# A change to a kernel

A Trainium2 kernel in raw Bass. Each change is traced through the code before it is run; then its result is given, and at the end why.

## The inputs

From the reference program:

~~~python
D_MODEL = 1024
BATCH = 1
SEQ = 512
DEPTH = 1
CTX_LEN = 256
GRID_W = 64
FOURIER_W = 512
FOURIER_GROUPS = 8
RWKV_W = D_MODEL - FOURIER_W
HEAD = 64
N_HEADS = RWKV_W // HEAD
N_DIR = 2
DECAY_RANK = 64
ICLR_RANK = 64
GATE_RANK = 128
D_FF = 2816
RWKV_PROJ_W = 3 * RWKV_W + N_DIR * DECAY_RANK + N_DIR * ICLR_RANK + GATE_RANK
PROJ_W = FOURIER_W + RWKV_PROJ_W
NORM_EPS = 1e-6
GN_EPS = 64e-5
KK_EPS = 1e-12
N_HEADS_2 = 8
HEAD_DIM = 64
D_ATT = N_HEADS_2 * HEAD_DIM
WIN_ROWS_MAX = 8
WIN_COLS = 16
D_CONV = 512
CONV_WIDTH = 31
N_GROUPS = 4
EXPERTS_PER_GROUP = 8
N_EXPERTS = N_GROUPS * EXPERTS_PER_GROUP
TOP_K_IN_GROUP = 2
D_EXPERT = 512
MOE_BLOCK = 128
NEG_INF = -1e30
Q0 = 0
K0 = Q0 + D_ATT
V0 = K0 + D_ATT
GLU0 = V0 + D_ATT
GA0 = GLU0 + 2 * D_CONV
GB0 = GA0 + D_MODEL
D_IN = GB0 + D_MODEL
_drawn_inputs = setup_inputs
def setup_inputs(seed=0):
    out = dict(first_inputs(seed))
    for name, value in second_inputs(seed + 1).items():
        if name != "x":
            out[name + "_2"] = value
    return out
def setup_inputs(seed=0):
    import zlib
    import numpy as np
    out = dict(_drawn_inputs(seed))
    spreads = {}
    factors = {'ctx': 3.136,
     'c_ctx': 5.579,
     'norm1_g': 2.714,
     'norm2_g': 3.098,
     'decay_w2': 8.0,
     'iclr_a2': 5.759,
     'k_k': 8.0,
     'k_a': 5.389,
     'gn_g': 8.0,
     'gn_b': 8.0,
     'fourier_g': 4.579,
     'ffn_conv_b': 6.745,
     'ctx_2': 3.907,
     'b_mod_2': 6.845,
     'norm_mix_2': 8.0,
     'rpb_2': 8.0,
     'conv_b_2': 8.0,
     'conv_ln_g_2': 8.0,
     'conv_ln_b_2': 8.0,
     'norm_ffn_2': 4.977,
     'b_router_group_2': 8.0,
     'b_router_expert_2': 8.0,
     'final_norm_2': 2.832}
    for name, (base, spread) in spreads.items():
        noise = np.random.default_rng([zlib.crc32(name.encode()), seed]).standard_normal(out[name].shape)
        drawn = base * np.exp(spread * noise) if base else spread * noise
        out[name] = jnp.asarray(drawn.astype(out[name].dtype))
    for name, factor in factors.items():
        out[name] = (out[name] * factor).astype(out[name].dtype)
    return out
~~~

## The kernel

This version passes the check below. Parts that the changes do not touch are left out, as marked.

~~~python
import collections
import itertools
import numpy as np
import concourse.bass as bass
import concourse.mybir as mybir
from concourse.alu_op_type import AluOpType as ALU
ACT = mybir.ActivationFunctionType
F32 = mybir.dt.float32
I32 = mybir.dt.int32
U32 = mybir.dt.uint32
AX = mybir.AxisListType.X
ADD, SUB, MUL, MAX = ALU.add, ALU.subtract, ALU.mult, ALU.max
P = 128
D, KD = 1024, 8
# ... lines 15 to 23 left out
N_EXP, N_GRP, PER_GRP, D_EXP = 32, 4, 8, 512
# ... lines 25 to 29 left out
N_COLS = N_TURN + OVER_TURNS
# ... lines 31 to 37 left out
WORDS = 57048
MOD_FIRST = [0, 4, 1, 5, 2, 6, 3, 7]
FIRST_ORDER = [*range(8, 16), *range(4, 8), 16, 17, 18]
# ... lines 41 to 43 left out
    at, out = 0, {}
# ... lines 45 to 91 left out
        of, at = p[:, None] % BLOCK + (0, 16, 48)[y], np.arange(SPAN)[None] + (0, 8, 32)[y]
# ... lines 93 to 109 left out
    half = SEQ // 2 + 1
# ... lines 111 to 176 left out
class Core:
    def __init__(self, nc, d, out):
        self.nc, self.d, self.out = nc, d, out
        self.mem = nc.alloc_sbuf_tensor("mem", [P, WORDS], F32)
        self.psum = nc.alloc_psum_tensor("psum", [P, 4096], F32)
        self.bank = [self.psum[:, 512 * i:512 * i + 512] for i in range(8)]
        self.vec = self.mem[:, 0:N_COL]
        self.const = self.mem[:, N_COL:N_COL + N_CONST]
        at = N_COL + N_CONST
# ... lines 186 to 191 left out
        self.ring_at = at
# ... lines 193 to 203 left out
    def sem(self, name):
        s = self.named.pop(name, None) or self.nc.alloc_semaphore(name)
        self.live.append(s)
        return s
# ... lines 208 to 216 left out
    def at(self, words, n):
        assert self.free_at + words + n <= WORDS, (self.free_at + words + n)
        return self.mem[:, self.free_at + words:self.free_at + words + n]
# ... lines 220 to 229 left out
    def frees(self, numbers, sem, per=1):
# ... lines 231 to 235 left out
    def send_weights(self, sp, upto=None):
# ... lines 237 to 250 left out
    for kt in range(KD):
# ... lines 252 to 265 left out
        last = pe.matmul(bank[g:g + 32, :], k.c("pick", 31 - j // 4, 32), x, start=j < 4, stop=j >= len(pieces) - 4, skip_group_check=True)
# ... lines 267 to 269 left out
        last = pe.matmul(bank[:, at + 16 * q:at + 16 * q + 8], rows[:, P * q:P * q + P], k.c("by_piece", 0, 8),
                         start=True, stop=True, skip_group_check=True)
# ... lines 272 to 287 left out
class Applied:
    def __init__(self, k, name, src, dst, parts, gain, shift, after=None):
        self.src, self.dst, self.parts, self.gain, self.shift, self.after = src, dst, parts, gain, shift, after
        self.done = k.sem(name + "_applied")
    def apply_tile(self, act, kt):
        for i, (a, n) in enumerate(self.parts):
            act.activation(self.dst[:, kt, a:a + n], self.src[:, kt, a:a + n], ACT.Identity, bias=self.shift(kt, i),
                           scale=self.gain(kt, i)).then_inc(self.done, 1)
    def apply(self, act):
        for kt in range(KD):
# ... lines 298 to 303 left out
def start_part(k, x, work, gains, early_places, norm):
# ... lines 305 to 307 left out
    at = work + KD * ALL
# ... lines 309 to 343 left out
        for kt in range(KD):
# ... lines 345 to 394 left out
        for kt in range(KD):
# ... lines 396 to 419 left out
    def vector(dve):
# ... lines 421 to 424 left out
        for b in range(4):
# ... lines 426 to 428 left out
            shift, scale = slice(2 * b, 2 * b + 2), slice(8 + 2 * b, 10 + 2 * b)
# ... lines 430 to 432 left out
            dve.tensor_tensor(mod[:, shift], two_by_t(turned[:, 8 * b:8 * b + 4]), by_t(k.v("ada_b", 2 * b, 2), 2), ADD).then_inc(s["shift"], 1)
            dve.wait_ge(s["scale"], b + 1)
            dve.wait_ge(s["shift"], b + 1)
            dve.tensor_tensor(gains[:, shift], mod[:, scale], by_t(k.v("norm1_g", 2 * b, 2), 2), MUL).then_inc(s["gains"], 1)
# ... lines 437 to 440 left out
class Norm:
    def __init__(self, k, name, work, stat, spread, tiles=KD, second=None, stat2=None):
        self.k, self.tiles, self.second = k, tiles, second
# ... lines 444 to 447 left out
        self.sq, self.summed, self.rooted, self.inverted, self.spread_done = (k.sem(f"{name}_{x}") for x in (
            "squared", "summed", "rooted", "inverted", "spread"))
    def square(self, act, m, src):
        if m >= 2:
            act.wait_ge(self.summed, m - 1)
# ... lines 453 to 457 left out
    def sum(self, pe, m):
        pe.wait_ge(self.sq, m + 1)
        for n, bank in enumerate((self.stat, self.stat2) if self.second else (self.stat,)):
# ... lines 461 to 463 left out
        last.then_inc(self.summed, 1)
    def take_root(self, act):
        act.wait_ge(self.summed, self.tiles)
        act.activation(self.root, self.stat[:, 0:P], ACT.Sqrt, bias=self.k.v("eps_norm"), scale=1.0 / (self.tiles * P)).then_inc(self.rooted, 1)
# ... lines 468 to 482 left out
def first_projection_stage(k, start, scan, norm, h, u, pad_rkv, convs, decay_loads, mod_places, A, R, K, B, r, kf, kk, vf, bonus_v, chunk_decay, wd, ad, late_weights,
# ... lines 484 to 486 left out
    order, tiles = FIRST_ORDER, len(FIRST_ORDER)
# ... lines 488 to 518 left out
    with nc.Block("first_projection") as block:
        @block.sync
        def _(sp):
            start.sync(sp)
            k.send_weights(sp, k.number("w_in", order[4]))
            sp.wait_ge(s["summed"], 2)
# ... lines 525 to 541 left out
        def _(pe):
            def part_of_tile(i, kts):
# ... lines 544 to 549 left out
                if kts[-1] == KD - 1:
                    last.then_inc(s["summed"], 1)
            def tile(i, m):
# ... lines 553 to 563 left out
                last.then_inc(s["summed"], 1)
# ... lines 565 to 631 left out
            pe.wait_ge(s["copied"], tiles)
# ... lines 633 to 660 left out
        def _(act):
# ... lines 662 to 677 left out
            for i, m in enumerate(order):
                act.wait_ge(s["summed"], i + 1)
# ... lines 680 to 723 left out
        def _(dve):
# ... lines 725 to 731 left out
            slots = 0
# ... lines 733 to 757 left out
            dve.wait_ge(s["summed"], tiles)
# ... lines 759 to 813 left out
        last = eng.tensor_tensor(x[:, 0:j, j:32], x[:, 0:j, j:32], part, ADD).then_inc(step, 1)
    return last
ScanPart = collections.namedtuple("ScanPart", "sync gpsimd tensor scalar vector")
def scan_part(k, A, R, K, B, vf, Y, chunk_decay, work, after_v, before_y, r_at, r_dram, r_stored, mixed_dram, mixed_at, loads):
# ... lines 818 to 826 left out
    S, tmp_p = pair(work[:, 10240:10752], 8), work[:, 10752:11008]
# ... lines 828 to 831 left out
    of = lambda x, q, h: x[:, q // 4, 4 * h + q % 4]
# ... lines 833 to 847 left out
    over = lambda x, n=8: x.rearrange("p (q t) -> p q t", q=1).broadcast_to([x.shape[0], n, x.shape[1]])
# ... lines 849 to 867 left out
    half = lambda i, x: k.psum[:, 512 + 1024 * i:1536 + 1024 * i].rearrange("p (g x t) -> p g x t", g=8, x=2)[:, :, x]
# ... lines 869 to 872 left out
    def blocks_out(queue, c, hs=(0, 1)):
# ... lines 874 to 877 left out
    def inverse_in(queue, c, hs=(0, 1)):
# ... lines 879 to 959 left out
    def tensor(pe, first):
        def lower(c, bank, pieces=both):
# ... lines 962 to 966 left out
        def columns_v(i):
# ... lines 968 to 973 left out
            else:
                pe.wait_ge(s["n"], 1 + first_banks.index(bank))
# ... lines 976 to 984 left out
        def own_keys(p, beside=None):
            if p == 0:
                pe.wait_ge(s["n"], 1 + first_banks.index(G1))
# ... lines 988 to 1266 left out
    def vector(dve, first):
        def take_n(c, bank):
# ... lines 1269 to 1271 left out
            dve.tensor_tensor(lower_of(c), eight(bank[:, :]), over(k.c("scan_l", 0, 64)), MUL).then_inc(s["n"], 1)
        def take_ka(p):
# ... lines 1274 to 1276 left out
            dve.tensor_tensor(Mka, eight(G1[:, :]), over(k.c("scan_a", 0, 64)), MUL).then_inc(s["ka"], 1)
        def take_mr(p, i):
# ... lines 1279 to 1284 left out
            dve.tensor_tensor(Mr[p % 2][:, i], half(i, 1), over(k.c("scan_r", 0, 64)), MUL).then_inc(s["mr"], 1)
# ... lines 1286 to 1290 left out
        def take_corner(p, bank):
            dve.wait_ge(s["e_mm"], p + 1)
            dve.tensor_tensor(E, eight(bank[:, 0:256]), over(eye_right), ADD).then_inc(s["e"], 1)
# ... lines 1294 to 1301 left out
        dve.tensor_copy(TT[:, :, 32:64], over(eye_right)).then_inc(s["tt"], 1)
# ... lines 1303 to 1348 left out
class Residual:
    def __init__(self, k, name, per, tiles_of, rhs, gate, x, dst, banks=(0, 1, 2, 3), norm=None):
        self.k, self.per, self.tiles_of, self.rhs, self.gate, self.x, self.dst = k, per, tiles_of, rhs, gate, x, dst
        self.banks, self.norm = [k.bank[b] for b in banks], norm
        self.summed, self.done = k.sem(name + "_summed"), k.sem(name + "_done")
    def product(self, pe, m):
# ... lines 1355 to 1358 left out
        for g, cols in pieces:
# ... lines 1360 to 1363 left out
            if g != pieces[-1][0]:
                last.then_inc(self.summed, 1)
        last.then_inc(self.summed, 1)
    def addition(self, dve, m):
        dve.wait_ge(self.summed, self.per * (m + 1))
# ... lines 1369 to 1519 left out
class SevenSquare:
    N, COLS, PAIRS = KD // 2, SEQ // 2, KD // 2
    def __init__(self, k, name, rhs, gate, x, dst, banks, s_places, t_places, v_kept):
# ... lines 1523 to 1526 left out
        self.s1, self.s2, self.s4 = ([s.rearrange("p (k m) -> p k m", k=n) for s in places] for places in s_places)
# ... lines 1528 to 1739 left out
        before = self.joined, 2 * (self.OWN - 1) * m + 2 * (i - 2) + 2 - row
# ... lines 1741 to 1868 left out
class SecondMod:
# ... lines 1870 to 1879 left out
    def rows_by_product(self, pe, g):
# ... lines 1881 to 1891 left out
        for kt in range(KD):
            r = slice(32 * (kt % 4), 32 * (kt % 4) + 32)
# ... lines 1894 to 1906 left out
    def add(self, dve):
# ... lines 1908 to 1916 left out
        gain = k.small[:, 24:40].rearrange("p (k t) -> p k t", t=2)
        dve.tensor_tensor(gain, mod[:, 8:16], by_t(k.v("norm_mix", 0, 8), 8), MUL).then_inc(self.added, 1)
        dve.wait_ge(self.added, 3)
        dve.tensor_tensor(k.small[:, 40:48], gain[:, :, 0], k.v("final_g", 0, 8), MUL).then_inc(self.added, 1)
class LateMod:
    def __init__(self, k, acc, rows, banks, buffers):
        self.k, self.acc, self.rows, self.sums, self.turned_to = k, acc, rows, *banks
        self.buffers = buffers
        self.acc_done, self.mm, self.rows_done, self.turned, self.added, self.step = (
            k.sem("late_mod_" + n) for n in ("acc", "mm", "rows", "turned", "added", "step"))
# ... lines 1927 to 1935 left out
        for kt in range(KD):
# ... lines 1937 to 1955 left out
def mix_out_stage(k, Y, bonus_v, gate_in, g2, gated, mixed, work, mixed_spread, quarters_of, gate, x, x_loads, x1, norm, gains, mod, s_places, t_places, v_kept):
# ... lines 1957 to 1961 left out
    s = {n: k.sem("mix_out_" + n) for n in ("sq", "var_mm", "root", "inverse", "spread", "scaled", "based",
                                            "gate_mm", "gate", "fourier", "done", "gains", "x_in", "cleared")}
    left, right = slice(0, 256), slice(256, 512)
    banks = ([k.bank[4 + p][:, left] for p in range(4)], [k.bank[5][:, right], k.bank[6][:, right], k.bank[7][:, right], k.bank[7][:, left]],
             k.bank[2][:, left], k.bank[3][:, left])
    r = SevenSquare(k, "w_out", quarters_of, gate, lambda m, half: x(m)[:, half], x1, banks, s_places, t_places, v_kept)
    pairs = range(r.PAIRS)
    with nc.Block("mix_out") as block:
# ... lines 1970 to 1982 left out
        def _(pe):
            def gate_product(ct):
                pe.matmul(k.bank[4 + ct][:, :], g2[:, P * ct:P * ct + P], gate_in, start=True, stop=True).then_inc(s["gate_mm"], 1)
# ... lines 1986 to 2035 left out
        def _(act):
# ... lines 2037 to 2040 left out
            for ct in range(KC):
# ... lines 2042 to 2044 left out
                act.wait_ge(s["gate_mm"], ct + 1)
# ... lines 2046 to 2084 left out
OutputPart = collections.namedtuple("OutputPart", "sync tensor scalar vector summed root_turned logits gate_row normed")
def w_o_part(k, mix, gate, x, x4, norm, gains, shift, expert_gate, gate_row, w_router, work, r_root, experts, y_zeroed):
    r = Residual(k, "w_o", 1, halves(k, "w_o"), mix, gate, lambda m: x[:, m], x4)
    s = {n: k.sem("w_o_" + n) for n in ("router", "gains", "shifted", "shift_sum", "router_gained", "shift_mm", "bias", "diagonal", "gate_mm", "gate_row",
# ... lines 2089 to 2093 left out
    gate_bank, logit_bank, turned, root_bank = k.bank[7], k.bank[5], k.bank[6], k.bank[7]
    bias = k.v("router_b", 0, 36)
    def sync(sp):
        k.send_weights(sp)
        sp.dma_start(w_router.rearrange("p k n -> p (k n)"), k.d["w_router"]).then_inc(s["router"], 16)
# ... lines 2099 to 2106 stand in the diff
            for i in (m, m + 1):
                half = slice(64 * (i % 2), 64 * (i % 2) + 64)
                last = pe.matmul(logit_bank[half, :], w_router[:, i], x4[:, i], start=m == 0, stop=m == KD - 2, skip_group_check=True)
            if m == KD - 2:
                last.then_inc(s["logit_mm"], 1)
        def spread_gate(half):
# ... lines 2113 to 2118 left out
            last.then_inc(s["gate_mm"], 1)
# ... lines 2120 to 2145 left out
    def scalar(act):
        warm_root(k, act)
        for m in range(KD):
            if m in (2, 3):
                act.wait_ge(s["gate_mm"], m - 1)
# ... lines 2151 to 2154 left out
    def vector(dve):
        each = lambda x: x.rearrange("p (k n) -> p k n", n=1).broadcast_to([P, KD, 64])
        dve.tensor_tensor(gains, k.mod[1][:, 32:40, 0], k.v("norm_ffn", 0, 8), MUL).then_inc(s["gains"], 1)
        for kt in range(KD):
            dve.tensor_scalar(diagonal[:, kt], k.c("ident"), expert_gate(kt), None, MUL).then_inc(s["diagonal"], 1)
        dve.wait_ge(s["router"], 16)
        dve.tensor_tensor(shifted, w_router, each(shift), MUL).then_inc(s["shifted"], 1)
# ... lines 2162 to 2174 left out
    return OutputPart(sync, tensor, scalar, vector, r.summed, s["root_turned"], (turned, s["logits"]), s["gate_row"], s["normed"])
# ... lines 2176 to 2181 left out
class ContextNorm:
    def __init__(self, k, x, squares, work, bank):
        self.k, self.x, self.squares, self.bank = k, x, squares, bank
        self.root, self.inverse = k.at(work, 64), k.at(work + 64, 64)
        self.landed, self.sq, self.summed, self.rooted, self.inverted, self.spread_done, self.done = (
            k.sem("context_" + n) for n in ("landed", "squared", "summed", "rooted", "inverted", "spread", "normal"))
# ... lines 2188 to 2192 left out
    def sum(self, pe):
        for kt in range(KD):
# ... lines 2195 to 2199 left out
        last.then_inc(self.summed, 1)
    def take_root(self, act):
        act.wait_ge(self.summed, 1)
# ... lines 2203 to 2216 left out
    def modulate(self, act):
        shift, gain = self.k.mod[1], self.k.small[:, 24:40].rearrange("p (k t) -> p k t", t=2)
        act.wait_ge(self.done, 1)
        for kt in range(KD):
            act.activation(self.x[:, kt], self.x[:, kt], ACT.Identity, bias=shift[:, kt, 1:2], scale=gain[:, kt, 1:2]).then_inc(self.modulated, 1)
def ffn_stage(k, norm2, x1, gain, shift, h, hidden, up_places, down_args, mod, norm, context, proj):
    nc = k.nc
    s = {n: k.sem("ffn_" + n) for n in ("normal", "both", "total", "root1", "inverse1", "spread2")}
    apply = Applied(k, "norm2", h, h, [(0, SEQ)], gain, shift, after=s["normal"])
# ... lines 2226 to 2230 left out
    with nc.Block("ffn_up") as block:
# ... lines 2232 to 2388 left out
        def _(dve):
# ... lines 2390 to 2443 left out
            dve.wait_ge(norm.summed, KD)
# ... lines 2445 to 2454 left out
def block_one(k):
# ... lines 2456 to 2467 left out
    rows, two = slice(0, P), [(d, slice(HEAD * d, HEAD * d + HEAD)) for d in range(2)]
# ... lines 2469 to 2486 left out
    chunk_decay = k.mem[:, k.decay_at:k.decay_at + 96].rearrange("p (n q) -> p n q", q=8)
# ... lines 2488 to 2492 left out
    x_low, x_high, mixed_at = context_of(0), context_of(10240), context_of(16384)
    x = lambda m: (x_low, x_high)[m // 4][:, 2 * (m % 4):2 * (m % 4) + 2]
# ... lines 2495 to 2531 left out
class SecondProjection:
# ... lines 2533 to 2563 left out
        for half in range(2):
# ... lines 2565 to 2616 left out
        for kt in range(KD):
# ... lines 2618 to 2625 left out
        for kt in range(KD):
# ... lines 2627 to 2667 left out
        s, last = self.s, len(self.PAIRS) - 1
# ... lines 2669 to 2743 left out
    def scalar(self, act):
        k, s, last = self.k, self.s, len(self.PAIRS) - 1
        shift, gain = k.mod[1], k.small[:, 40:48]
# ... lines 2747 to 2751 left out
        for kt in range(KD):
            act.wait_ge(s["normal"], kt + 1)
            act.activation(self.h[:, kt], self.h[:, kt], ACT.Identity, bias=shift[:, kt, 0:1], scale=gain[:, kt:kt + 1]).then_inc(s["applied"], 1)
# ... lines 2755 to 2803 left out
        for kt in range(KD):
# ... lines 2805 to 2826 left out
        k, s, last = self.k, self.s, len(self.PAIRS) - 1
        for kt in range(KD):
# ... lines 2829 to 2873 left out
def attention_stage(k, q, kf, v_ctx, v_win, att, biases, sums, work_p, work_t, reload, blank, y_dram, y_zeroed):
# ... lines 2875 to 2885 left out
    heads = (slice(0, 64), slice(64, 128))
# ... lines 2887 to 3020 left out
def merge_stage(k, att, conv, gate_a, gate_b, mix, norm, mean):
    nc = k.nc
    s = {n: k.sem("merge_" + n) for n in ("summed", "a", "b", "mix", "mean_mm", "mean", "mean_spread", "centred", "scaled", "silu")}
    for g in range(2):
        k.freed[k.number("w_att", g)] = [(s["summed"], 4 * (g + 1))]
        k.freed[k.number("w_conv", g)] = [(s["summed"], 8 + 4 * (g + 1))]
    with nc.Block("merge") as block:
# ... lines 3028 to 3031 left out
        def _(pe):
            def products(n, m):
# ... lines 3034 to 3047 left out
                last.then_inc(s["summed"], 1)
# ... lines 3049 to 3080 left out
        def _(dve):
            def gate_attention(m):
                dve.wait_ge(s["summed"], m + 1)
# ... lines 3084 to 3096 left out
            for m in range(4, KD):
                gate_attention(m)
            for m in range(KD):
                dve.wait_ge(s["summed"], 8 + m + 1)
                dve.tensor_tensor(gate_b[:, m], gate_b[:, m], k.bank[m % 4][:, :], MUL).then_inc(s["b"], 1)
# ... lines 3102 to 3108 stand in the diff
    at = {"early": work, "late": work + D_EXP}
    ends = {"early": work + D_EXP, "late": 6144}
    def shaped(x, dims):
        if len(dims) == 2:
            return x.rearrange("p (a b) -> p a b", a=dims[0])
# ... lines 3114 to 3141 left out
    sel = [[k.at(at_rows + D + 512 * n + P * a, P) for a in range(4)] for n in range(2)]
    one_own = k.at(at_places, D).rearrange("p (q h n) -> p q h n", q=8, h=2)
    one_pos = k.at(at_places, D).rearrange("p (q n) -> p q n", q=8)
    of_count = k.c("quarter", 0, 224).rearrange("p (n t) -> p n t", n=32)
    halves_of_x = [x[:, 4 * (i % 2):4 * (i % 2) + 4, P * (i // 2):P * (i // 2) + P] for i in range(8)]
    x_banks = (0, 2, 3, 5)
# ... lines 3148 to 3154 stand in the diff
    def sync(sp):
# ... lines 3156 to 3162 stand in the diff
        pool.wait_ge(s["table"], 1)
        gather(pool, 1)
    def tensor(pe):
        for i in range(8):
            if i >= 4:
                pe.wait_ge(s["x_rows"], i - 3)
            for j in range(4):
                last = pe.transpose(k.bank[x_banks[i % 4]][:, P * j:P * j + P], halves_of_x[i][:, j], k.c("ident"))
            last.then_inc(s["x_turned"], 1)
        pe.wait_ge(s["rank_in"], 1)
        m = M.rearrange("p a n -> p (a n)")
        pe.matmul(ranks[:, 0:128], k.c("before"), m, start=True, stop=False, skip_group_check=True)
        pe.matmul(ranks[:, 32:64], k.c("ones"), m[:, 0:32], start=False, stop=False, skip_group_check=True)
        pe.wait_ge(s["rank_in"], 3)
        pe.matmul(ranks[:, 64:160], k.c("ones"), sums[:, 0:3].rearrange("p a n -> p (a n)"), start=False, stop=True,
                  skip_group_check=True).then_inc(s["rank"], 1)
        pe.wait_ge(s["x_rows"], 5)
# ... lines 3180 to 3192 stand in the diff
            last = pe.matmul(indices, sel[1][a], k.c("slot_value", 2 * a + 1, 1), start=a == 0, stop=a == 3, skip_group_check=True)
        last.then_inc(s["index_mm"], 1)
    def table_mm(pe):
        pe.wait_ge(s["table_in"], 4)
        for q in range(8):
            last = pe.matmul(found, one_own[:, q].rearrange("p h n -> p (h n)"), numbers[:, q], start=q == 0, stop=q == 7, skip_group_check=True)
        last.then_inc(s["table_mm"], 1)
    def over_mm(pe):
        pe.wait_ge(s["over_in"], 2)
        for q in range(8):
            last = pe.matmul(over_found, one_pos[:, q], over_numbers[:, q], start=q == 0, stop=q == 7, skip_group_check=True)
        last.then_inc(s["over_mm"], 1)
    def scalar(act):
        act.wait_ge(out.normed, 1)
        for i in range(8):
            tt, half = i // 2, slice(512 * (i % 2), 512 * (i % 2) + 512)
            act.wait_ge(s["x_turned"], i + 1)
            bank = k.bank[x_banks[i % 4]]
            ins = act.activation(tok_rows[tt][:, half], bank[:, :], ACT.Copy, scale=r_root[:, tt:tt + 1])
            if i % 2:
                ins.then_inc(s["rows"], 1)
            act.activation(halves_of_x[i], bank.rearrange("p (j n) -> p j n", j=4), ACT.Copy).then_inc(s["x_rows"], 1)
        act.wait_ge(s["step"], route_steps["group_shifted"])
        act.activation(ex, ex, ACT.Exp).then_inc(s["exped"], 1)
        act.wait_ge(s["step"], route_steps["pair_shifted"])
        act.activation(top[1], top[1], ACT.Exp).then_inc(s["exped"], 1)
    def over(x, n):
# ... lines 3220 to 3228 left out
    def step(dve, ins, wait=True):
# ... lines 3230 to 3233 left out
    def vector(dve):
        def first_max(x, n, peak, one):
            step(dve, dve.tensor_reduce(peak, x, AX, MAX))
            t = tie[:, :, 0:n]
            step(dve, dve.tensor_tensor(t, x, over(peak, n), ALU.is_equal))
# ... lines 3239 to 3241 left out
            step(dve, dve.tensor_tensor(one, t, over(least, n), ALU.is_equal))
# ... lines 3243 to 3249 left out
        step(dve, dve.tensor_tensor(L, raw, over(r_root.rearrange("p (a n) -> p a n", n=1), 36), MUL))
# ... lines 3251 to 3257 left out
        step(dve, dve.scalar_tensor_tensor(out=masked, in0=one_e[0], scalar=NEG, in1=picked, op0=MUL, op1=ADD))
        first_max(masked, 8, top[1], one_e[1])
        step(dve, dve.tensor_tensor(either, one_e[0], one_e[1], ADD))
        dve.tensor_tensor(M.rearrange("p a (g e) -> p a g e", g=4), of_group, either.rearrange("p a (g e) -> p a g e", g=1).broadcast_to([P, 4, 4, 8]),
                          MUL).then_inc(s["rank_in"], 1)
        dve.wait_ge(s["rank_in"], 1)
        step(dve, dve.tensor_tensor(sums[:, 0:4:3], M[:, 0:4:2], M[:, 1:4:2], ADD))
        dve.tensor_tensor(sums[:, 1], sums[:, 0], M[:, 2], ADD).then_inc(s["rank_in"], 1)
        dve.tensor_tensor(sums[:, 2], sums[:, 0], sums[:, 3], ADD).then_inc(s["rank_in"], 1)
# ... lines 3267 to 3270 left out
        step(dve, dve.tensor_tensor(ex, L[:, :, 0:4], over(gmax, 4), SUB), wait=False)
# ... lines 3272 to 3274 left out
        dve.wait_ge(s["rank"], 1)
        rank = ranks[:, 0:128].rearrange("p (a n) -> p a n", a=4)
        step(dve, dve.tensor_tensor(R, far, rank[:, :, 0:4], ADD))
        for n in range(2):
            for a in range(4):
                dve.tensor_tensor(sel[n][a].rearrange("p (h n) -> p h n", h=2), order, each(R[:, a, 2 * n:2 * n + 2], SUBROWS),
                                  ALU.is_equal).then_inc(s["selected"], 1)
# ... lines 3282 to 3285 left out
        dve.tensor_tensor(numbers[:, :, 0:64].rearrange("p q (t n) -> p q t n", t=2),
                          X.rearrange("p i a (t n) -> p (i a) t n", t=1).broadcast_to([P, 8, 2, 32]), value, MUL).then_inc(s["table_in"], 1)
        dve.wait_ge(s["exped"], 2)
# ... lines 3289 to 3296 left out
        dve.tensor_tensor(numbers[:, :, 64:66].rearrange("p (c t) n -> p c t n", c=2), X[:, :, :, N_EXP - 2:N_EXP], of_pair, MUL).then_inc(s["table_in"], 1)
    def index(dve):
        dve.wait_ge(s["index_mm"], 1)
        dve.tensor_scalar(table[:, 1:2, 1], indices, BLANK, float(SEQ - 1), ADD, ALU.min).then_inc(s["table"], 1)
    def places(dve):
        dve.wait_ge(s["rows_out"], 64)
        for half in range(2):
            q = slice(4 * half, 4 * half + 4)
            of_own = own[:, q].rearrange("p (q h n) -> p q h n", h=1, n=1).broadcast_to([P, 4, 2, SUBROWS])
            dve.tensor_tensor(one_own[:, q], order.rearrange("p h n -> p (h n)").rearrange("p (q h n) -> p q h n", q=1, h=2).broadcast_to([P, 4, 2, SUBROWS]), of_own,
                              ALU.is_equal).then_inc(s["table_in"], 1)
        step(dve, dve.tensor_tensor(chosen, X, all_pairs(iota), MUL), wait=False)
        step(dve, dve.tensor_reduce(chain[:, 1:33].rearrange("p (n o) -> p n o", o=1), of_count, AX, ADD))
        step(dve, dve.tensor_reduce(per_pair(expert), chosen, AX, ADD), wait=False)
# ... lines 3311 to 3314 left out
        step(dve, dve.scalar_tensor_tensor(out=own, in0=over_n, scalar=-float(SUBROWS), in1=own, op0=MUL, op1=ADD), wait=False)
# ... lines 3316 to 3318 left out
        step(dve, dve.scalar_tensor_tensor(out=place, in0=over_n, scalar=0.5, in1=place, op0=ALU.is_gt, op1=MUL))
        step(dve, dve.tensor_tensor(place, place, expert, ADD))
        step(dve, dve.scalar_tensor_tensor(out=slot, in0=place, scalar=float(SUBROWS), in1=own, op0=MUL, op1=ADD))
# ... lines 3322 to 3325 left out
        step(dve, dve.scalar_tensor_tensor(out=pos, in0=turn, scalar=-float(P), in1=pos, op0=MUL, op1=ADD), wait=False)
# ... lines 3327 to 3329 left out
        which = k.c("iota", 31, OVER + 1).rearrange("p (o n) -> p o n", n=1).broadcast_to([P, OVER + 1, 32])
# ... lines 3331 to 3334 left out
        dve.tensor_copy(k.over_i, k.over_f).then_inc(s["counted"], 1)
    def take_table(dve):
        dve.wait_ge(s["table_mm"], 1)
        of = found[:, 0:64].rearrange("p (t n h) -> p t n h", t=2, h=2)
        for h in range(2):
            rows = slice(SUBROWS * h, SUBROWS * h + SUBROWS)
            dve.tensor_scalar(table[rows, 2:4, 1], of[rows, 1, 2:4, h], BLANK, float(SEQ - 1), ADD, ALU.min).then_inc(s["table"], 1)
            dve.tensor_scalar(table[rows, 4:N_TURN, 1], of[rows, 1, 4:N_TURN, h], BLANK, None, ADD).then_inc(s["table"], 1)
            dve.tensor_scalar(table[rows, 0:N_TURN, 0], of[rows, 0, :, h], BLANK, None, ADD).then_inc(s["table"], 1)
        for h in range(2):
            rows = slice(SUBROWS * h, SUBROWS * h + SUBROWS)
            step(dve, dve.tensor_scalar(last_token[rows], found[rows, 62 + h:63 + h], BLANK, None, ADD), wait=False)
            step(dve, dve.tensor_copy(slot_weight[rows], found[rows, 64 + h:65 + h]))
        for half in range(2):
            q = slice(4 * half, 4 * half + 4)
            dve.tensor_tensor(one_pos[:, q], every(k.c("iota", 0, P), 4), each(pos[:, q], P), ALU.is_equal).then_inc(s["over_in"], 1)
    def take_over(dve):
        dve.wait_ge(s["over_mm"], 1)
# ... lines 3353 to 3367 stand in the diff
        self.stream = []
        for n in range(N_TURN):
            self.stream += [(name, n, h) for name in ("w_gate", "w_upe") for h in range(2)]
            downs = [n - 1] if 0 < n < N_TURN - 2 else [n - 1, n] if n == N_TURN - 2 else [n] if n else []
            self.stream += [("w_downe", m, h) for m in downs for h in range(2)]
        self.number = {m: i for i, m in enumerate(self.stream)}
        self.last = {name: [k.sem(f"moe_last_{name}_landed_{i}") for i in range(2)] for name in ("w_upe", "w_downe")}
        self.uses = [len(range(i, len(self.stream) - 4, self.SLOTS)) for i in range(self.SLOTS)]
    def view(self, slot, name):
        return self.slots[slot].rearrange("p (k n) -> p k n", k=4 if name == "w_downe" else KD)
    def landings(self, slot, use):
        return 16 * (use + 1) + (48 if slot < 8 and use >= 1 else 0)
    def weights(self, name, n, h):
# ... lines 3381 to 3383 left out
        slot = 2 * ("w_gate", "w_upe", "w_downe").index(name) + h
        return self.view(slot, name), self.landed[slot], self.landings(slot, self.uses[slot] + n - N_TURN)
    def load(self, sp, name, e, slot):
        src = self.d[name][bass.ds(e, 1)].rearrange("a p n -> (a p) n")
        sp.dma_start(self.slots[slot], src).then_inc(self.landed[slot], 16)
    def send(self, sp, first, end):
        for i in range(first, end):
            name, n, h = self.stream[i]
            self.wait_free(sp, i)
            self.load(sp, name, 2 * n + h, i % self.SLOTS)
    def send_quarters(self, sp):
        for turn in range(2):
            for first, name, done in ((0, "w_gate", self.gate_mm), (2, "w_upe", self.up_mm)):
                for quarter in range(4):
# ... lines 3398 to 3401 left out
                    for slot in (4 * turn + first, 4 * turn + first + 1):
                        to, n, h = self.stream[self.SLOTS + slot]
                        cols = slice(D * quarter, D * quarter + D)
                        sp.dma_start(self.slots[slot][:, cols], self.d[to][2 * n + h][:, cols]).then_inc(self.landed[slot], 16)
    def wait_free(self, sp, i):
        if i >= self.SLOTS:
            before, m, _ = self.stream[i - self.SLOTS]
            done = {"w_gate": self.gate_mm, "w_upe": self.up_mm, "w_downe": self.down_mm}[before]
            sp.wait_ge(done, m + 1)
    def send_last(self, sp):
        for before, name in ((4, "w_upe"), (2, "w_downe")):
# ... lines 3413 to 3415 left out
            for part in range(2):
                cols = slice(2 * D * part, 2 * D * part + 2 * D)
                for h, i in enumerate(ends):
                    sp.dma_start(self.slots[i % self.SLOTS][:, cols], self.d[name][N_EXP - 2 + h][:, cols]).then_inc(self.last[name][part], 16)
class Gather:
    def __init__(self, k, table, h_dram, at):
        self.table, self.h_dram = table, h_dram
        self.rows = [k.at(at + D * i, D) for i in range(2)]
        self.landed = [k.sem(f"moe_gathered_{i}") for i in range(2)]
    def send(self, pool, n):
        pool.indirect_dma_start(self.rows[n % 2], None, self.h_dram, bass.IndirectOffsetOnAxis(self.table[:, n, 1:2].bitcast(U32), 0),
                                bounds_check=SEQ - 1, oob_is_err=False).then_inc(self.landed[n % 2], 16)
def moe_stage(k, out, route, experts, gain, shift, y_zeroed, table, gather_rows, y_dram, at_rows, at_work, gate_row, weights, last_token, slot_weight, x_out, x_turned):
# ... lines 3429 to 3431 left out
    y = [k.at(at_rows + 2 * D + D * i, D) for i in range(2)]
    x = k.at(at_work, D).rearrange("p (k n) -> p k n", k=KD)
    act_g, hid = k.at(at_work + D, D_EXP), k.at(at_work + D + D_EXP, D_EXP)
    hid_t = k.at(4724, D_EXP).rearrange("p (k n) -> p k n", k=4)
    final_row, at_token, diagonal, y_last = (experts.slots[6][:, a:a + n] for a, n in ((0, D), (D, SEQ), (D + SEQ, SEQ), (2 * D, D)))
# ... lines 3437 to 3443 stand in the diff
    stored = [k.sem(f"moe_stored_{i}") for i in range(2)]
    scattered = (8, 7)
    read_back = [k.sem(f"moe_read_back_{tt}") for tt in range(4)]
    halves = (slice(0, SUBROWS), slice(SUBROWS, P))
    eight = lambda x: x.rearrange("p (k n) -> p k n", k=KD)
# ... lines 3449 to 3451 left out
    def gather(pool, n):
        pool.wait_ge(x_turned, n - 1)
        gather_rows.send(pool, n)
    def scatter(pool, n):
        pool.wait_ge(s["y"], n + 1)
        pool.indirect_dma_start(y_dram, bass.IndirectOffsetOnAxis(table[:, n, 0:1].bitcast(U32), 0), y[n % 2], None,
                                bounds_check=N_PAIR - 1, oob_is_err=False).then_inc(stored[n % 2], 16)
    def turn_x(pe, n):
# ... lines 3460 to 3462 left out
        for kt in range(KD):
            last = pe.transpose(k.bank[kt // 4][:, P * (kt % 4):P * (kt % 4) + P], rows[n % 2][:, P * kt:P * kt + P], k.c("ident"))
        last.then_inc(x_turned, 1)
    def both_experts(pe, bank, name, n, xs, tiles, cols=slice(0, 512)):
        pair = [experts.weights(name, n, h) for h in range(2)]
        in_halves = n == LAST and name == "w_upe"
# ... lines 3469 to 3482 stand in the diff
    def gate_up(pe, n):
# ... lines 3484 to 3495 stand in the diff
            pe.wait_ge(s["hid_t"], n)
        for kt in range(4):
            last = pe.transpose(k.bank[4][:, P * kt:P * kt + P], hid[:, kt:D_EXP:4], k.c("ident"))
        last.then_inc(s["h_turned"], 1)
    def down(pe, n, banks=(5, 6)):
        pe.wait_ge(s["hid_t"], n + 1)
# ... lines 3502 to 3508 stand in the diff
        pe.wait_ge(s["y"], LAST)
        pair = [experts.weights("w_downe", LAST, h)[0] for h in range(2)]
        for kt in range(4):
            if kt % 2 == 0:
                pe.wait_ge(experts.last["w_downe"][kt // 2], 32)
            for half in range(2):
                for h in range(2):
                    last = pe.matmul(k.bank[5 + half][halves[h], :], hid_t[:, kt, halves[h]], pair[h][:, kt, 512 * half:512 * half + 512],
                                     start=kt == 0, stop=kt == 3, skip_group_check=True)
        last.then_inc(down_mm, 1)
    def act_part(act, n):
        if n:
            act.wait_ge(x_turned, n + 1)
            act.wait_ge(up_mm, n)
        else:
            act.wait_ge(half_turned, 1)
        for kt in range(KD if n else 4):
            ins = act.activation(x[:, kt], k.bank[kt // 4][:, P * (kt % 4):P * (kt % 4) + P], ACT.Identity, bias=shift(kt), scale=gain(kt))
            if n == 0:
                ins.then_inc(s["x_low"], 1)
# ... lines 3529 to 3537 stand in the diff
            act.wait_ge(s["hid"], n)
        act.activation(act_g, k.bank[2][:, :], ACT.Silu).then_inc(s["silu"], 1)
    def dve_hidden(dve, n):
        dve.wait_ge(s["silu"], n + 1)
        dve.wait_ge(up_mm, n + 1)
# ... lines 3543 to 3545 left out
    def dve_turned(dve, n):
# ... lines 3547 to 3549 left out
        dve.tensor_copy(hid_t.rearrange("p k n -> p (k n)"), k.bank[4][:, :]).then_inc(s["hid_t"], 1)
    def dve_rows(dve, n, dst, banks=(5, 6)):
        dve.wait_ge(down_mm, n + 1)
        for half in range(2):
            cols = slice(512 * half, 512 * half + 512)
            ins = dve.tensor_tensor(dst[:, cols], k.bank[banks[half]][:, :], gate_row[:, cols], MUL)
        ins.then_inc(s["y"], 1)
    def dve_rows_out(dve, n, banks=(5, 6)):
        if n > 1:
            dve.wait_ge(stored[n % 2], 16 * (n // 2 if n < N_TURN else scattered[n % 2] + (n - N_TURN) // 2))
        dve_rows(dve, n, y[n % 2], banks)
    def over_turns(eng, run, again):
        eng.wait_ge(route.counted, 1)
# ... lines 3563 to 3570 left out
    with nc.Block("w_o_and_experts") as block:
        @block.sync
        def _(sp):
            out.sync(sp)
            route.sync(sp)
            experts.send_quarters(sp)
            experts.send(sp, 18, len(experts.stream) - 4)
            experts.send_last(sp)
            sp.wait_ge(down_mm, LAST - 1)
            sp.dma_start(final_row, k.d["final_row"]).then_inc(s["final_row"], 16)
            def over(o):
# ... lines 3582 to 3585 left out
                for h in range(2):
                    e = sp.value_load(k.over_i[0:1, 2 * o + h:2 * o + h + 1], min_val=0, max_val=N_EXP - 1)
                    for i, name in enumerate(("w_gate", "w_upe", "w_downe")):
                        experts.load(sp, name, e, 2 * i + h)
# ... lines 3590 to 3603 left out
            over_turns(sp, over, again)
            sp.wait_ge(s["out_stored"], 64)
        @block.gpsimd
        def _(pool):
            route.gpsimd(pool)
            pool.wait_ge(y_zeroed, 16)
            pool.wait_ge(table_done, 7)
# ... lines 3611 to 3616 left out
            pool.wait_ge(table_done, 9)
            def over(o):
# ... lines 3619 to 3623 left out
            over_turns(pool, over, lambda: None)
        @block.tensor
        def _(pe):
            out.tensor(pe)
            route.tensor(pe)
            for n in range(N_TURN):
                gate_up(pe, n)
                if n == 0:
                    route.table_mm(pe)
                if n == 1:
                    route.over_mm(pe)
# ... lines 3635 to 3642 left out
            def over(o):
# ... lines 3644 to 3668 left out
            over_turns(pe, over, lambda: last_sums(1))
        @block.scalar
        def _(act):
            out.scalar(act)
            route.scalar(act)
# ... lines 3674 to 3676 left out
            def over(o):
# ... lines 3678 to 3688 left out
            over_turns(act, over, lambda: last_norm(1))
        @block.vector
        def _(dve):
# ... lines 3692 to 3716 left out
            route.vector(dve)
            dve_first_part(dve)
            route.index(dve)
            route.places(dve)
            for n in range(N_TURN):
                dve_hidden(dve, n)
                if n == 0:
                    route.table(dve)
                if n == 1:
                    route.over(dve)
# ... lines 3727 to 3733 left out
            def over(o):
# ... lines 3735 to 3753 left out
            over_turns(dve, over, lambda: last_sums(1))
def block_two(k, proj):
# ... lines 3756 to 3768 left out
    merge_stage(k, att, conv, ga, gb, mix, Norm(k, "layer_norm", 6144, k.bank[4], k.bank[6], tiles=KC), k.at(7424, P))
    k.frees_later([k.number("w_o", g) for g in range(4)], "w_o_summed", 2)
    experts = Experts(k, 10240)
    w_router = three(4096, KD, 64)
    table = k.at(4608, 2 * N_COLS).bitcast(I32).rearrange("p (b t) -> p b t", t=2)
    weights = k.at(4672, 8).rearrange("p (t c) -> p t c", t=4)
    k.over_f, k.over_i = k.at(4680, OVER + 2), k.at(4700, OVER + 2).bitcast(I32)
    h_dram = nc.dram_tensor("h_rows", [SEQ, D], F32, kind="Internal").ap()
# ... lines 3777 to 3779 left out
    gather_rows = Gather(k, table, h_dram, 0)
    norm_ffn, gains = Norm(k, "norm_ffn", 39104, k.bank[4], None), k.small[:, 48:56]
    r_root, shift = k.small[:, 56:60], m2[:, 24:32, 0]
    out = w_o_part(k, mix, lambda m: m2[:, 16 + m, 0:1], x, x4, norm_ffn, gains, shift, lambda m: m2[:, 40 + m, 0:1], gate_row, w_router, 4724, r_root,
                   experts, y_zeroed)
    x_turned = k.sem("moe_x_turned")
    route = route_part(k, out, x4, r_root, experts, weights, table, h_dram, 4724, 38912, 2 * D, gather_rows.send,
                       last_token, slot_weight, x_turned)
    moe_stage(k, out, route, experts, lambda kt: gains[:, kt:kt + 1], lambda kt: m2[:, 24 + kt, 0:1], y_zeroed, table, gather_rows, y_dram, 0, 38912,
              gate_row, weights, last_token, slot_weight, x4, x_turned)
def order_of_use(k):
    for g in MOD_FIRST:
        k.put("ada1", g)
    slots = iter(range(8, 24))
    for i, m in enumerate(FIRST_ORDER):
        if i >= 2:
            k.put("w_in", m)
        for g in itertools.islice(slots, 2 if i == 7 else 1):
# ... lines 3798 to 3813 left out
        k.put("w_in2_g", g)
    for g in (2, 3, 0, 1):
        k.put("w_in2_q", g)
    for g in range(4, 12):
        k.put("w_in2_g", g)
# ... lines 3819 to 3825 stand in the diff
    order_of_use(k)
    block_two(k, block_one(k))
def kernel(**inputs):
    import concourse.bacc as bacc
    from concourse.bass_utils import run_bass_kernel_spmd
# ... lines 3831 to 3837 left out
~~~

## The check

Each version is built for the chip and then run in the instruction-level simulator with its race detector on. The run must end, and the outputs must be finite and agree with the reference within bounds. A version can fail by a data race, a semaphore race, a deadlock, NaN or inf, wrong values, a read of memory that it has not written, or a refusal by the build. The simulator fills memory that was never written with NaN and refuses most reads of bytes that still belong to an earlier tile.

## Change 1, to the kernel above

~~~diff
--- before.py
+++ after.py
@@ -2099,8 +2099,10 @@
         experts.send(sp, 0, 6)
         sp.wait_ge(y_zeroed, 16)
         experts.send(sp, 6, 7)
+        sp.wait_ge(r.summed, KD // 2)
+        experts.send(sp, 7, 8)
         sp.wait_ge(r.summed, KD)
-        experts.send(sp, 7, 9)
+        experts.send(sp, 8, 10)
     def tensor(pe):
         def logits(m):
             pe.wait_ge(r.done, m + 2)
@@ -3102,7 +3104,7 @@
                 dve.wait_ge(s["a"], m + 1)
                 dve.wait_ge(s["b"], m + 1)
                 dve.tensor_tensor(mix[:, m], gate_a[:, m], gate_b[:, m], ADD).then_inc(s["mix"], 1)
-Routing = collections.namedtuple("Routing", "sync gpsimd tensor scalar vector index_mm table_mm over_mm index places table over counted table_done")
+Routing = collections.namedtuple("Routing", "sync gpsimd tensor select_rest first_x scalar vector index_mm table_mm over_mm index places table over counted table_done")
 FAR = 4096.0
 def route_part(k, out, x, r_root, experts, weights, table, h_dram, work, at_rows, at_places, gather, last_token, slot_weight, x_turned):
     nc = k.nc
@@ -3148,7 +3150,7 @@
     ranks, indices, found = k.bank[7][:, 0:160], k.bank[6][:, 0:1], k.bank[7][:, 256:322]
     over_found = k.bank[7][:, 384:384 + 2 * OVER_TURNS]
     tok_rows = [k.at(D * tt, D) for tt in range(4)]
-    s = {n: k.sem("route_" + n) for n in ("step", "exped", "rank_in", "rank", "selected", "half_turned", "index_mm", "table_in", "table_mm", "over_in",
+    s = {n: k.sem("route_" + n) for n in ("step", "exped", "rank_in", "rank", "selected", "half_turned", "mid_turned", "index_mm", "table_in", "table_mm", "over_in",
                                          "over_mm", "table", "rows", "rows_out", "x_turned", "x_rows", "counted")}
     iota = k.c("iota", 0, 32)
     n_step = [0]
@@ -3156,7 +3158,6 @@
         for tt in range(4):
             sp.wait_ge(s["rows"], tt + 1)
             sp.dma_start(h_dram[P * tt:P * tt + P], tok_rows[tt]).then_inc(s["rows_out"], 16)
-        experts.send(sp, 9, 10)
     def gpsimd(pool):
         pool.wait_ge(s["rows_out"], 64)
         pool.wait_ge(x_turned, 1)
@@ -3180,13 +3181,23 @@
         for a in range(4):
             pe.wait_ge(s["rows"], a + 1)
             pe.wait_ge(s["selected"], a + 1)
-            for kt in range(KD):
-                last = pe.matmul(k.bank[kt // 4][:, P * (kt % 4):P * (kt % 4) + P], tok_rows[a][:, P * kt:P * kt + P], sel[0][a],
-                                 start=a == 0 and kt % 4 == 0, stop=a == 3, skip_group_check=True)
-                if a == 3 and kt == 3:
-                    last.then_inc(s["half_turned"], 1)
+            last = select(pe, a, range(4))
+        last.then_inc(s["half_turned"], 1)
+        for a in range(4):
+            last = select(pe, a, range(4, 6))
+        last.then_inc(s["mid_turned"], 1)
+        pe.wait_ge(s["x_rows"], 8)
+    def first_x(kt):
+        return k.bank[3 if kt >= 6 else kt // 4][:, P * (kt % 4):P * (kt % 4) + P]
+    def select(pe, a, tiles):
+        for kt in tiles:
+            last = pe.matmul(first_x(kt), tok_rows[a][:, P * kt:P * kt + P], sel[0][a], start=a == 0 and kt in (0, 4, 6), stop=a == 3,
+                             skip_group_check=True)
+        return last
+    def select_rest(pe):
+        for a in range(4):
+            last = select(pe, a, range(6, KD))
         last.then_inc(x_turned, 1)
-        pe.wait_ge(s["x_rows"], 8)
     def index_mm(pe):
         pe.wait_ge(s["selected"], 8)
         for a in range(4):
@@ -3353,15 +3364,15 @@
         of = over_found.rearrange("p (t n) -> p t n", t=2)
         for t in range(2):
             dve.tensor_scalar(table[:, N_TURN:N_COLS, t], of[:, t], BLANK, None, ADD).then_inc(s["table"], 1)
-    return Routing(sync, gpsimd, tensor, scalar, vector, index_mm, table_mm, over_mm, index, places, take_table, take_over, s["counted"],
-                   (s["half_turned"], s["table"]))
+    return Routing(sync, gpsimd, tensor, select_rest, first_x, scalar, vector, index_mm, table_mm, over_mm, index, places, take_table, take_over, s["counted"],
+                   (s["half_turned"], s["mid_turned"], s["table"]))
 route_steps = {"group_shifted": 29, "pair_shifted": 30}
 class Experts:
     SLOTS = 10
     def __init__(self, k, at):
         self.k, self.d = k, k.d
-        self.slots = [k.at(at + 4096 * i, 4096) for i in range(6)] + [k.at(41088, 4096), k.at(at + 4096 * 6, 4096)] + [
-            k.mem[:, k.ring_at + 4096 * i:k.ring_at + 4096 * (i + 1)] for i in range(2)]
+        self.slots = [k.at(at + 4096 * i, 4096) for i in range(6)] + [
+            k.at(41088, 4096), k.mem[:, k.ring_at:k.ring_at + 4096], k.at(at + 4096 * 6, 4096), k.mem[:, k.ring_at + 4096:k.ring_at + 8192]]
         self.landed = [k.sem(f"moe_weights_landed_{i}") for i in range(self.SLOTS)]
         self.first_quarters = {name: k.sem("moe_first_quarters_" + name) for name in ("w_gate", "w_upe")}
         self.gate_mm, self.up_mm, self.down_mm = k.sem("moe_gate_mm"), k.sem("moe_up_mm"), k.sem("moe_down_mm")
@@ -3437,7 +3448,7 @@
     yr = k.mem[:, k.ring_at:k.ring_at + 8192].rearrange("p (t c w) -> p t c w", t=4, c=2)
     squares = k.at(0, D)
     total, root, inverse, from_tile = (k.small[:, a:a + 4] for a in (0, 4, 8, 12))
-    half_turned, table_done = route.table_done
+    half_turned, mid_turned, table_done = route.table_done
     s = {n: k.sem("moe_" + n) for n in ("x", "x_low", "x_high", "silu", "hid", "h_turned", "hid_t", "y", "final_row", "from_tile", "at_token", "diagonal", "first", "sums", "both", "square", "root", "inverse",
                                         "out", "out_stored")}
     gate_mm, up_mm, down_mm = experts.gate_mm, experts.up_mm, experts.down_mm
@@ -3469,14 +3480,14 @@
         if not in_halves:
             for _, landed, value in pair:
                 pe.wait_ge(landed, value)
-        for kt in range(tiles):
+        for kt in tiles:
             if in_halves and kt % 4 == 0:
                 pe.wait_ge(experts.last[name][kt // 4], 32)
             if n == 0 and name == "w_gate":
                 pe.wait_ge(s["x_low" if kt < 4 else "x_high"], kt % 4 + 1)
             for h in range(2):
                 last = pe.matmul(bank[halves[h], :], xs[:, kt, halves[h]], pair[h][0][:, kt, cols],
-                                 start=kt == 0, stop=kt == tiles - 1, skip_group_check=True)
+                                 start=kt == 0, stop=kt == (4 if name == "w_downe" else KD) - 1, skip_group_check=True)
             if n < 2 and name != "w_downe" and kt in (1, 3, 5):
                 last.then_inc(experts.first_quarters[name], 1)
         return last
@@ -3484,12 +3495,15 @@
         if n:
             pe.wait_ge(s["x"], n)
             pe.wait_ge(s["silu"], n)
-        both_experts(pe, k.bank[2], "w_gate", n, x, KD).then_inc(gate_mm, 1)
+        if n == 0:
+            both_experts(pe, k.bank[2], "w_gate", n, x, range(4))
+            route.select_rest(pe)
+        both_experts(pe, k.bank[2], "w_gate", n, x, range(0 if n else 4, KD)).then_inc(gate_mm, 1)
         if n == 0:
             route.index_mm(pe)
         if n:
             pe.wait_ge(s["hid"], n)
-        both_experts(pe, k.bank[3], "w_upe", n, x, KD).then_inc(up_mm, 1)
+        both_experts(pe, k.bank[3], "w_upe", n, x, range(KD)).then_inc(up_mm, 1)
     def turn_hidden(pe, n):
         pe.wait_ge(s["hid"], n + 1)
         if n:
@@ -3502,7 +3516,7 @@
         if n:
             pe.wait_ge(s["y"], n)
         for half in range(2):
-            last = both_experts(pe, k.bank[banks[half]], "w_downe", n, hid_t, 4, slice(512 * half, 512 * half + 512))
+            last = both_experts(pe, k.bank[banks[half]], "w_downe", n, hid_t, range(4), slice(512 * half, 512 * half + 512))
         last.then_inc(down_mm, 1)
     def last_down(pe):
         pe.wait_ge(s["hid_t"], LAST + 1)
@@ -3529,9 +3543,11 @@
         if n:
             ins.then_inc(s["x"], 1)
     def dve_first_part(dve):
-        dve.wait_ge(x_turned, 1)
+        dve.wait_ge(mid_turned, 1)
         for kt in range(4, KD):
-            dve.tensor_scalar(x[:, kt], k.bank[kt // 4][:, P * (kt % 4):P * (kt % 4) + P], gain(kt), shift(kt), MUL, ADD).then_inc(s["x_high"], 1)
+            if kt == 6:
+                dve.wait_ge(x_turned, 1)
+            dve.tensor_scalar(x[:, kt], route.first_x(kt), gain(kt), shift(kt), MUL, ADD).then_inc(s["x_high"], 1)
     def act_silu(act, n):
         act.wait_ge(gate_mm, n + 1)
         if n:
@@ -3819,7 +3835,7 @@
     for name in ("w_att", "w_conv"):
         for g in range(2):
             k.put(name, g)
-    for g in range(4):
+    for g in (0, 2, 3, 1):
         k.put("w_o", g)
 def build(nc, d, out):
     k = Core(nc, d, out)
~~~

### Trace

1. The hunks, in order.
   - `w_o_part.sync`: stream entry 7 goes out at `r.summed` 4; entries 8 and 9 at `r.summed` 8.
   - `Routing` gains `select_rest` and `first_x`; there is a new semaphore `mid_turned`.
   - `route.sync` loses `experts.send(sp, 9, 10)`.
   - `route.tensor`: the selection is split into tiles 0-3 (bank 0), 4-5 (bank 1) and 6-7 (now bank 3, columns 256-511); the `x_rows` 8 wait precedes the last part.
   - `Experts.slots`: slot 7 becomes ring words 0-4095, slot 8 becomes `at + 4096 * 6`.
   - `both_experts` takes ranges, and `stop` is rewritten.
   - `gate_up(0)` is split around `select_rest`; `dve_first_part` waits twice.
   - The `w_o` put order becomes 0, 2, 3, 1.

2. Are stream entries lost or sent twice? The sends are (0,6), (6,7), (7,8), (8,10), then `send_quarters` for entries 10-17, then 18 up to `len - 4`. With two experts a turn and 32 experts there are 16 turns. The stream holds 4 + 13·6 + 8 + 6 = 96 entries, so the last plain entry is 91. Every entry below 10 is sent exactly once. `landings` adds 48 for `slot < 8`, and the quarters still go to slots 0-7 by index, so the moved memory changes no count.

3. Does moving slot 8 to `at + 4096 * 6` (10240 + 24576 = 34816, up to 38912) touch live bytes? The old code loaded this memory, as slot 7, after `sp.wait_ge(r.summed, KD)`. The new load stands after the same wait. Its last entry is now 88 (down 14) instead of 87 (down 13). The printed late buffers `x` at 38912, `act_g` at 39936 and `hid_t` at 4724 lie outside it, and `final_row` and its neighbours stay in slot 6 at 41088, so the span stays clear of them.

4. Does `yr`, the 8192 ring words, meet a later weight read? Ring 0 now ends with entry 87 (down 13) and ring 1 with 89 (down 14). Before, they ended with 88 and 89, both down 14. Ring 0 is therefore free earlier than before, and ring 1 is unchanged. `send_last` uses entries 92-95, slots 2-5, and the over turns load slots 0-5. The read-back waits are in left-out lines, but the need has only become weaker.

5. Does entry 7 overwrite unread `w_o` weights at `r.summed` 4? `Residual` has `per` 1, and `frees_later(..., "w_o_summed", 2)` gives group g as finished at 2(g+1). So at 4 the matmuls of groups 0 and 1 are complete; TensorE matmuls complete in program order, as the Trainium skill's TensorE page states.
   - Ring words 0-4095 must then hold just groups 0 and 1. A group is 8·256 = 2048 words, so 8192 words hold four.
   - With four places, the order 0, 2, 3, 1 puts groups 1 and 0 in places 0 and 1 exactly when the first `w_o` number is 1 modulo 4.
   - The printed first loop gives 8 `ada1` + 13 `w_in` + 16 from `slots` = 37, which is 1 modulo 4. The tail before `w_o` (4 q, 8 g, 2 + 2) is 16.
   - The middle puts and the ring's place rule are left out, so this residue is supported but not proved.
   - The reordered load cannot deadlock: the four `w_o` groups need only what the merge frees, not one another.

6. Entry 9 into ring 1 now goes after `r.summed` 8 rather than after four `rows` waits. Groups 2 and 3 have been read by then. `tok_rows` are `k.at(D * tt)`, measured from `free_at`, not ring words. The removed position guarded nothing printed.

7. Bank 3 as a home for tiles 6 and 7: who else uses it? `x_banks` puts transposes 2 and 6 there, and ScalarE reads them. `pe.wait_ge(s["x_rows"], 8)` ends `route.tensor`, after which only `gate_up(0)` runs `select_rest`; by then all eight reads are complete, since each increment sits on the second and last read of its bank. Bank 2, written by the first gate half, is covered by the same wait. Bank 0's transposes 0 and 4 are covered by the kept `x_rows` 5, and bank 1 is not in `x_banks`.

8. `has_written`: for a = 0, `start` is set at kt 0, 4 and 6, the first matmul in each of banks 0, 1 and 3. Tiles 1-3, 5 and 7 then find cleared bits and overwrite; a = 1, 2, 3 accumulate. That is the PSUM page's rule. Could the two open groups interfere? The gate group of tiles 0-3 stays open in bank 2 while selection runs in bank 3, and zero regions are per bank. They do not.

9. Collisions between engines. ScalarE reads bank 0 after `half_turned`, while PE writes bank 1, then 2, then 3. VectorE reads bank 1 after `mid_turned`, when PE is past it. VectorE reads bank 3 only after `x_turned` 1. PE next writes bank 3 in `w_upe`, after gate tile 7 has waited `x_high` 4 (`kt % 4 + 1`), which tile 7's bank-3 read raises. `turn_x` for n = 1 comes later still, after the same wait.

10. Deadlock around the split gate? Gate tile 0 needs `x_low` 1, which ScalarE gives after `half_turned`; `half_turned` precedes it on PE, and `act_part(0)` does not wait on `x_turned`. `select_rest` then needs nothing new and raises `x_turned`; VectorE writes tiles 6 and 7, and gate tiles 6 and 7 follow. Tiles 4 and 5 need only `mid_turned`. No cycle.

11. Do later `tok_rows` reads by `select_rest` meet an overwrite? `rows[1]` at word 1024 is gathered after `pool.wait_ge(x_turned, 1)`. `one_own` at 2048 is written by VectorE in `places`, which follows `dve_first_part` and its `x_turned` 1. `act_g` at 39936 is `sel[0]`; SiLU writes it after `gate_mm` 1, issued behind `select_rest`. `hid`, on `sel[1]`, follows `up_mm` 1, behind `index_mm`.

12. Build-level details. The matmul at kt 3 of the first half carries `first_quarters`, and its returned value gets no second increment; kt 7 carries `gate_mm` alone. `stop` lands at kt 7, or 3 for `w_downe`. The three-element `table_done` is unpacked into three names. The 13 new `Routing` values match 13 fields: sync, gpsimd, tensor, select_rest, first_x, scalar, vector, index_mm, table_mm, over_mm, index, places, table would be 13, with over, counted and table_done making 16. Corrected count: 16 fields and 16 values, in the same order. `route.select_rest` and `route.first_x` resolve.

13. Weighing. No certain fault appears. The riskiest access is the load of slot 7 into ring 0 at half of `w_o`. It is closed by `sp.wait_ge(r.summed, KD // 2)` together with `for g in (0, 2, 3, 1)`, given the residue of step 5. If that residue were wrong, a data race would be met first. The forecast is a pass.

Verdict before the run: it passes the check (chance of passing: 82 in 100).

### Result

The version passed the check. It also gave the right result on a Trainium2 chip.

## Why change 1 passed

A near version failed with a data race:

~~~text
RaceCondition: Single-core race (core 0)
WRITE(mem) without proper synchronization with prior op READ(mem) which is PE instruction #5276, but this WRITE is only synchronized with PE instructions through #5270. The current op is SDMA packets on HWDGE queue of SP (qSPDynamicHW) engines 0,1,2,3,4,5,6,7,8,9,10,11,12,13,14,15 (#296 on engine 0).
Prior Instruction I-13936 :  PE Matmult wait:S[weights_loaded_3]>=448 out=[dt.float32@psum_set:[[4096, 128], [1, 512]]] in=[dt.float32@mem_set+46803:[[57048, 128], [1, 512]], dt.float32@mem_set+9715:[[57048, 128], [1, 128]]] start_tensor_calc=True stop_tensor_calc=False tile_size=(128, 128) tile_position=(0, 0) 
[cut]
~~~

From that version to this one (the hunks that bear on the fault; 4 others are left out):

~~~diff
--- before.py
+++ after.py
@@ -3371,5 +3373,5 @@
         self.k, self.d = k, k.d
         self.slots = [k.at(at + 4096 * i, 4096) for i in range(6)] + [
-            k.at(41088, 4096), k.mem[:, k.ring_at + 4096:k.ring_at + 8192], k.at(at + 4096 * 6, 4096), k.mem[:, k.ring_at:k.ring_at + 4096]]
+            k.at(41088, 4096), k.mem[:, k.ring_at:k.ring_at + 4096], k.at(at + 4096 * 6, 4096), k.mem[:, k.ring_at + 4096:k.ring_at + 8192]]
         self.landed = [k.sem(f"moe_weights_landed_{i}") for i in range(self.SLOTS)]
         self.first_quarters = {name: k.sem("moe_first_quarters_" + name) for name in ("w_gate", "w_upe")}
@@ -3834,5 +3836,5 @@
         for g in range(2):
             k.put(name, g)
-    for g in range(4):
+    for g in (0, 2, 3, 1):
         k.put("w_o", g)
 def build(nc, d, out):
~~~

The easiest break is stream entry 7, sent after `sp.wait_ge(r.summed, KD // 2)` while half of `w_o` is still unread. With `per` 1 and two tiles a group, that wait proves only groups 0 and 1 finished, so the half ring it overwrites must hold exactly those. Two lines secure this: slot 7 is `k.mem[:, k.ring_at:k.ring_at + 4096]`, and `for g in (0, 2, 3, 1)` puts groups 0, 2, 3, 1 in places 1, 2, 3, 0, so the lower half holds groups 1 and 0.

The near version kept `range(4)`, which gives groups 0, 1, 2, 3 the places 1, 2, 3, 0, and gave slot 7 the upper half, places 2 and 3: groups 1 and 2. Its message names a DMA write unordered with a matmul waiting for `S[weights_loaded_3]>=448`. At 16 a load, 448 is the 28th load of place 3; counting numbers from zero that is 111. If that is one of the four `w_o` groups, `w_o` starts at 108 to 111, and only 109, 1 modulo 4, puts groups 0 and 1 in the lower half in the version that passed. The reader is therefore group 2's matmul, PE #5276, while the write was ordered only through #5270. The place rule itself is in left-out lines; the name and value in the message support it. The rule that decides the case, that a write must be ordered after every earlier read of its bytes, comes from the message; the slot addresses and the load order come from the code.

The trace in hindsight. The forecast was right. Step 5 decided it, asking which two groups the lower ring half holds. Its residue, "supported but not proved", rested on left-out puts; the near message and the pass together support it, since 448 / 16 = 28 gives number 111, and only group 2 there, with group 0 at 109, 1 modulo 4, fits the pass. Its claim that the reordered load "cannot deadlock" leaned on the left-out `send_weights`; the finished run settles that. Step 12's "The 13 new `Routing` values match 13 fields" is false: there are 16 of each, as the same step then says. The counts in step 2 (96 entries), step 3 (entry 88, down 14) and step 4 (87 and 89) recount correctly. Step 4's read-back waits stayed in left-out lines, and the pass covers them.

To carry over. When a prefetch is moved up to a half-way count, list which groups occupy the overwritten ring places, from load order and starting residue, and check that the count proves exactly those groups read.
